# A change to a kernel

A Trainium2 kernel in raw Bass. Each change is traced through the code before it is run; then its result is given, and at the end why.

## The inputs

From the reference program:

~~~python
D_MODEL = 1024
BATCH = 1
SEQ = 256
DEPTH = 1
N_MEM = 256
D_MIX = D_MODEL
N_HEADS_A = 8
N_KV_A = 2
HEAD_DIM_A = 64
GQA_GROUP = N_HEADS_A // N_KV_A
WINDOW = 128
BLOCK = 128
NUM_BUCKETS = 32
MAX_EXACT = NUM_BUCKETS // 2
MAX_DISTANCE = 128
N_HEADS_B = 4
HEAD_DIM_B = 128
CHUNK = 128
CONV_WIDTH = 4
N_HEADS_X = 4
HEAD_DIM_X = D_MODEL // N_HEADS_X
N_GROUPS = 4
EXPERTS_PER_GROUP = 8
N_EXPERTS = N_GROUPS * EXPERTS_PER_GROUP
TOP_K = 2
D_EXPERT = 512
EPS = 1e-6
NEG_INF = -1e30
W_A_Q = N_HEADS_A * HEAD_DIM_A
W_A_KV = N_KV_A * HEAD_DIM_A
W_B = N_HEADS_B * HEAD_DIM_B
IN_WIDTHS = (W_A_Q, W_A_KV, W_A_KV, W_B, W_B, W_B, W_B, N_HEADS_B, N_HEADS_B)
D_IN = sum(IN_WIDTHS)
IN_SPLITS = tuple(int(c) for c in np.cumsum(IN_WIDTHS)[:-1])
kernel_name = 'hymba_swa_mlstm_hmoe_layer'
~~~

The reference program's inputs, by name, type and shape:

~~~text
x: float32 [1, 256, 1024]
mem: float32 [1, 256, 1024]
rel_bias_table: float32 [32, 8]
norm_mix: float32 [1, 1024]
w_in: float32 [1, 1024, 2824]
attn_sinks: float32 [1, 8]
conv_w: float32 [1, 4, 1, 1024]
conv_b: float32 [1, 1024]
gate_bias_i: float32 [1, 4]
gate_bias_f: float32 [1, 4]
mlstm_norm: float32 [1, 512]
w_out: float32 [1, 1024, 1024]
norm_cross: float32 [1, 1024]
norm_mem: float32 [1, 1024]
w_cq: float32 [1, 1024, 1024]
w_ck: float32 [1, 1024, 1024]
w_cv: float32 [1, 1024, 1024]
w_co: float32 [1, 1024, 1024]
norm_moe: float32 [1, 1024]
w_router_group: float32 [1, 1024, 4]
b_router_group: float32 [1, 4]
w_router_expert: float32 [1, 1024, 32]
b_router_expert: float32 [1, 32]
w_exp_gate: float32 [1, 32, 1024, 512]
w_exp_up: float32 [1, 32, 1024, 512]
w_exp_down: float32 [1, 32, 512, 1024]
norm_final: float32 [1024]
~~~

## The kernel

This version passes the check below. Parts that the changes do not touch are left out, as marked.

~~~python
from contextlib import ExitStack
import concourse.bass as bass
from concourse import mybir
F32 = mybir.dt.float32
I32 = mybir.dt.int32
ALU = mybir.AluOpType
ACT = mybir.ActivationFunctionType
AX_X = mybir.AxisListType.X
P = 128
T = 256
NT = T // P
D = 1024
KD = D // P
# ... lines 14 to 24 left out
RING = 6
# ... lines 26 to 28 left out
K_ID, K_TRIU, K_STRICT, K_MTS, K_MST, K_ONES, K_SLOT, K_RG, K_RE = (
    0, 128, 256, 384, 512, 640, 768, 896, 900)
K_ALL = 932
R_MIX, R_CROSS, R_MEM, R_MOE, R_MLSTM, R_CW, R_CB, R_ALL = 0, 8, 16, 24, 32, 36, 68, 76
B_ALL = 8 + 8 + 36
ORDER_OF_JOBS = """
    dve rows xT0a xT0b xT1a xT1b gates    act U0    dve bcum    act U1 bias    dve R0 R1
# ... lines 36 to 44 stand in the diff
        if word in ("dve", "act"):
# ... lines 46 to 56 stand in the diff
        out[name] = (bank, seen.get(bank, 0), last.get(bank))
        seen[bank] = seen.get(bank, 0) + 1
        freed[bank, by] = freed.get((bank, by), 0) + 1
        last[bank] = (by, freed[bank, by])
    return out, last
class Lane:
    def __init__(self, eng, chain):
        self.eng, self.chain, self.count, self.last = eng, chain, {}, None
    def did(self, ins, sem=None):
        sem = self.chain if sem is None else sem
        self.count[sem.name] = self.count.get(sem.name, 0) + 1
        ins.then_inc(sem, 1)
        self.last = (sem, self.count[sem.name])
    def settle(self):
        self.eng.wait_ge(*self.last)
def hymba_layer(nc, x, mem, rel_bias_table, w_in, w_out, w_cq, w_ck, w_cv, w_co, w_exp_gate, w_exp_up,
                w_exp_down, norm_final, vectors, biases, routers, const_tile, const_bands, out):
    jobs, last_of_bank = job_table()
    with ExitStack() as ctx:
        def sb(name, shape, dt=F32):
            return ctx.enter_context(nc.sbuf_tensor(name, shape, dt))
        def sem(name):
            return ctx.enter_context(nc.semaphore(name))
        ring = [sb(f"ring{i}", [P, 8, 512]) for i in range(RING)]
# ... lines 81 to 89 left out
        hT = take(2048).rearrange("p (k t) -> p k t", k=KD)
# ... lines 91 to 93 left out
        hmT = hvo_f[:, 0:2048].rearrange("p (k t) -> p k t", k=KD)
# ... lines 95 to 107 left out
        wg8 = take(64).rearrange("p (k c) -> p k c", k=KD)
        wr = take(8 * 36).rearrange("p (k c) -> p k c", k=KD)
        cst = take(K_ALL)
        vecs = take(R_ALL)
# ... lines 112 to 137 left out
        gbias, sinks, rbias = small[:, 0:8], small[:, 8:16], small[:, 16:52]
# ... lines 139 to 146 left out
        def c3(ap, a):
            return ap.rearrange("p (a b) -> p a b", a=a)
        ident = cst[:, K_ID:K_ID + 128]
        ones = cst[:, K_ONES:K_ONES + 128]
        def over(ap, n):
            return ap.unsqueeze(2).to_broadcast([ap.shape[0], ap.shape[1], n])
        def again(ap, m):
            return ap.unsqueeze(1).to_broadcast([ap.shape[0], m, ap.shape[1]])
        bank = [ctx.enter_context(nc.psum_tensor(f"bank{i}", [P, 512], F32)) for i in range(8)]
        skew = nc.dram_tensor("skew_dram", [HA, P, 384], F32, kind="Internal").ap()
        s_x = [sem(f"s_x{t}") for t in range(NT)]
        s_mem, s_rows, s_cst, s_small = sem("s_mem"), sem("s_rows"), sem("s_cst"), sem("s_small")
# ... lines 159 to 165 stand in the diff
        c_dve, c_act, c_pool, c_pe = sem("c_dve"), sem("c_act"), sem("c_pool"), sem("c_pe")
        s_mean, s_root = sem("s_mean"), sem("s_root")
# ... lines 168 to 179 left out
        s_sig, s_hb = sem("s_sig"), sem("s_hb")
        s_z, s_pe_a, s_pn = sem("s_z"), sem("s_pe_a"), sem("s_pn")
# ... lines 182 to 188 stand in the diff
            eng.wait_ge(s_filled[b], before + 1)
            return bank[b]
        def freed(name, by):
            assert (name, jobs[name][0], by) in JOBS
            return s_freed[jobs[name][0], by]
# ... lines 194 to 199 left out
        N_PL = len(places)
        HVO = 6
        gain_f = hvo_f[:, 0:1024]
        hT_f = hT.rearrange("p k t -> p (k t)")
        xe, gu = hT_f[:, 0:1024].rearrange("p (k s) -> p k s", k=KD), [hT_f[:, 1024:1536], hT_f[:, 1536:2048]]
# ... lines 205 to 217 left out
        lg, gx, gq, ohg, el, eq, oh1, oh2, sel, posr = (
            r3(36), r3(4), r3(4), r3(4), r3(32), r3(32), r3(32), r3(32), r3(32), r3(32))
        gmax, gsum, mr, e1, e2, rr, g1, g2 = (r3(1) for _ in range(8))
# ... lines 221 to 225 left out
        s_we = [[sem(f"s_we{i}_{h}") for h in range(2)] for i in range(N_PL)]
# ... lines 227 to 251 left out
        def load_half(sp, e, which, place, half):
# ... lines 253 to 255 left out
            dst = places[place % N_PL][:, 4 * half:4 * half + 4, :].rearrange("p a b -> p (a b)").rearrange("p (k n) -> p k n", k=k // 2)
            sp.dma_start(dst, src).then_inc(s_we[place % N_PL][half], 16)
        def reached(eng, sem_, n):
            if not isinstance(n, int) or n > 0:
                eng.wait_ge(sem_, n)
        ORDER = ((0, 0), (0, 1), (1, 0), (1, 1), (0, 2), (1, 2))
        LAP = N_PL // 2
        def moe_sync(sp):
            def load(pair, j, n, halves=(0, 1)):
# ... lines 265 to 277 stand in the diff
                    for half in range(2):
                        for jj in (j, j + 1):
                            if half == 0:
                                sem_, count = ((s_gu, 2 * G - 2), (s_down, G - 1), (s_gu, 2 * G - 1))[j // 2]
                                reached(sp, sem_, count)
# ... lines 283 to 285 left out
            with sp.Fori(1, 3) as r:
                for i in range(LAP):
                    one_pair(LAP * r + i + 1, LAP * r + i + 1, i)
            sp.wait_ge(s_cnt, 1)
            with sp.If(sp.value_load(cmaxi[0:1, 0:1], min_val=0, max_val=T) > SLOTS):
                with sp.Fori(1, BLOCKS) as blk:
                    sp.wait_ge(s_down, PAIRS * blk)
                    for j in range(6):
                        load(0, j, j)
                    with sp.Fori(0, 3) as r:
                        for i in range(LAP):
                            one_pair(PAIRS * blk + LAP * r + i + 1, LAP * r + i + 1, i)
                sp.wait_ge(s_down, PAIRS * BLOCKS - 1)
            sp.wait_ge(s_down, PAIRS - 1)
            sp.dma_start(gain_f, norm_final.partition_broadcast(P)).then_inc(s_gain, 16)
            for t in range(NT):
                for half in range(2):
                    cols = slice(half * 512, (half + 1) * 512)
# ... lines 304 to 311 stand in the diff
            did(nc.scalar.activation(rr, rr, ACT.Exp), s_route_e)
            def one_pair(G, blk, r=None, i=None, first=False):
                for e in range(2):
                    n = 2 * G + e + 1
                    act.wait_ge(s_gu, n)
                    act.wait_ge(s_t, n)
                    nc.scalar.copy(gu[e], bank[6][:, :]).then_inc(s_gue, 1)
                    act.wait_ge(s_t, n + 2)
                    g_t = bank[7][:, :].rearrange("p (f s) -> p f s", f=4)[:, :, 0:64]
                    nc.scalar.activation(E_f[e].rearrange("p (f s) -> p f s", f=4), g_t, ACT.Exp, scale=-1.0).then_inc(s_ee, 1)
                reached(act, s_down, G + 1)
                reached(act, s_comb, G)
                nc.scalar.copy(O[:, 0:512], bank[4][:, :])
                nc.scalar.copy(O[:, 512:1024], bank[5][:, :]).then_inc(s_o, 1)
            all_pairs(act, one_pair)
            nc.scalar.copy(mark[:, 0:1], ones[:, 0:1]).then_inc(s_all_o, 1)
            for t in range(NT):
                for half in range(2):
                    act.wait_ge(s_sum, 2 * t + half + 1)
                    cols = slice(half * 512, (half + 1) * 512)
                    did(nc.scalar.activation(xn[:, t, cols], x_sb[:, t, cols], ACT.Square, scale=D ** -0.5,
                                             accum_out=oms[:, 2 * t + half:2 * t + half + 1]), s_sq)
        def moe_pe(pe, open_job, close_job, transposes):
            pe.wait_ge(s_zero, 1)
            def clear_y(t):
                for i in (2 * t, 2 * t + 1):
# ... lines 338 to 358 stand in the diff
            nc.tensor.matmul(b[:, 0:32], strict, sel[:, 0, :], start=True, stop=True)
            nc.tensor.matmul(b[:, 32:64], ones, sel[:, 0, :], start=True, stop=False)
# ... lines 361 to 369 stand in the diff
                n = j if r is None else 6 * (i + 1) + j
                before = (10 if n % N_PL < 6 else 9) * blk
                lap = 0 if r is None else 3 * r
                pe.wait_ge(s_we[n % N_PL][half], 16 * (before + lap + n // N_PL + 1))
                return places[n % N_PL]
            def gather(G):
                reached(pe, s_pg, G + 1)
                for k in range(KD):
                    for t in range(NT):
                        mm = nc.tensor.matmul(bank[4 + k // 4][:, (k % 4) * P:(k % 4 + 1) * P], xn[:, t, k * P:(k + 1) * P],
                                              Pg[:, t, :], start=(t == 0), stop=(t == NT - 1))
                mm.then_inc(s_gat, 1)
            def gate_up(blk, r, i, e):
                for k in range(KD):
                    if k % 4 == 0:
                        w = [expert_half(blk, r, i, 2 * e + m, k // 4) for m in range(2)]
                    for half in range(2):
                        mm = nc.tensor.matmul(bank[6][64 * half:64 * half + 64, :], xe[:, k, 64 * e:64 * e + 64], w[half][:, k, :],
                                              start=(k == 0), stop=(k == KD - 1))
                mm.then_inc(s_gu, 1)
            def turn(G, e):
                reached(pe, s_gue, 2 * G + e + 1)
                reached(pe, s_h, 2 * G + e)
                for f in range(4):
                    mm = nc.tensor.transpose(bank[7][:, f * P:(f + 1) * P], gu[e][:, f * P:(f + 1) * P], ident)
                mm.then_inc(s_t, 1)
            def combine(t, half):
                return nc.tensor.matmul(bank[2 * t + half][:, :], ST[:, t * P:(t + 1) * P], O[:, half * 512:(half + 1) * 512],
# ... lines 398 to 400 left out
            def one_pair(G, blk, r=None, i=None, first=False):
# ... lines 402 to 406 left out
                turn(G, 0)
                gate_up(blk, r, i, 1)
                turn(G, 1)
                reached(pe, s_sg, G + 1)
                for t in range(NT):
                    mm = nc.tensor.transpose(bank[6][:, t * P:(t + 1) * P], Sg[:, t, :], ident)
# ... lines 413 to 422 left out
                for f in range(4):
                    if f % 2 == 0:
                        w = [expert_half(blk, r, i, 4 + e, f // 2)[:, :, :].rearrange("p a b -> p (a b)") for e in range(2)]
                    for half in range(2):
                        for e in range(2):
                            lo = f * 1024 + half * 512
                            mm = nc.tensor.matmul(bank[4 + half][64 * e:64 * e + 64, :], hE[e][:, f * 64:(f + 1) * 64],
# ... lines 430 to 433 left out
            pe.wait_ge(s_all_st, 1)
            for t in range(NT):
# ... lines 436 to 445 stand in the diff
            def wide(ap, n):
                return ap.to_broadcast([P, NT, n])
            def first_of(values, top, ranks, onehot):
                n = values.shape[2]
                tt(onehot, values, wide(top, n), ALU.is_equal)
                tt(onehot, onehot, again(ranks, NT), ALU.mult)
                did(V.tensor_reduce(mr, onehot, AX_X, ALU.max))
# ... lines 453 to 460 stand in the diff
            did(V.tensor_tensor(gx, lg[:, :, 0:4], wide(gmax, 4), ALU.subtract), s_route)
            first_of(lg[:, :, 0:4], gmax, ranks_g, ohg)
            did(V.tensor_scalar(ohg, ohg, 1.0, -NEG, ALU.subtract, ALU.mult))
            settle()
            for t in range(NT):
                did(V.tensor_tensor(c3(el[:, t, :], 4), c3(lg[:, t, 4:36], 4), over(ohg[:, t, :], EG), ALU.add))
# ... lines 467 to 470 left out
            did(V.scalar_tensor_tensor(eq, oh1, 2 * NEG, el, ALU.mult, ALU.add))
# ... lines 472 to 476 left out
            tt(sel, oh1, oh2, ALU.add, s_M)
            b = filled(dve, "pos")
            did(V.tensor_reduce(cmaxf, b[:, 64:96], AX_X, ALU.max))
            did(V.scalar_tensor_tensor(posr, c3(b[:, 0:64], 2), 1.0, sel, ALU.add, ALU.mult), s_pos)
            settle()
            did(V.tensor_scalar(posm[:, :, 0:NE], posr, -1.0, None, ALU.add))
            settle()
            def gates_and_blocks():
                for blk in range(1, BLOCKS + 1):
                    n = NE if blk < BLOCKS else 2
                    did(V.tensor_scalar(posm[:, :, blk * NE:blk * NE + n], posr[:, :, 0:n], -1.0 - blk * SLOTS, None, ALU.add))
                did(V.tensor_copy(cmaxi[:, :], cmaxf), s_cnt)
                dve.wait_ge(s_logit_e, 1)
                did(V.tensor_reduce(gsum, gq, AX_X, ALU.add))
                dve.wait_ge(s_route_e, 1)
                did(V.tensor_scalar(g1, rr, 1.0, None, ALU.add))
# ... lines 493 to 497 left out
                tt(oh1, oh1, wide(g1, 32), ALU.mult)
                tt(oh2, oh2, wide(g2, 32), ALU.mult)
                for blk in range(BLOCKS):
                    did(V.tensor_tensor(comb[:, :, blk * NE:(blk + 1) * NE], oh1, oh2, ALU.add))
                settle()
            slots = cst[:, K_SLOT:K_SLOT + 64]
            def select(G):
                for e in range(2):
                    for t in range(NT):
                        ins = V.tensor_scalar(Pg[:, t, 64 * e:64 * e + 64], slots, posm[:, t, bass.ds(2 * G + e, 1)], None, ALU.is_equal)
                ins.then_inc(s_pg, 1)
            def evacuate_gathered(G):
                reached(dve, s_gat, G + 1)
                for half in range(2):
                    ins = V.tensor_tensor(xe[:, 4 * half:4 * half + 4, :], c3(bank[4 + half][:, :], 4),
                                          over(vecs[:, R_MOE + 4 * half:R_MOE + 4 * half + 4], P), ALU.mult)
                ins.then_inc(s_xe, 1)
# ... lines 515 to 518 left out
            def one_pair(G, blk, r=None, i=None, first=False):
                step = [0]
                def chain(ins):
                    step[0] += 1
                    ins.then_inc(c_moe, 1)
# ... lines 524 to 527 left out
                for e in range(2):
                    for t in range(NT):
                        ins = V.tensor_scalar(Sg[:, t, 64 * e:64 * e + 64], slots, posm[:, t, bass.ds(2 * G + e, 1)],
                                              comb[:, t, bass.ds(2 * G + e, 1)], ALU.is_equal, ALU.mult)
                ins.then_inc(s_sg, 1)
                for e in range(2):
# ... lines 534 to 537 left out
                    turned = bank[7][:, :].rearrange("p (f s) -> p f s", f=4)
                    E4 = E_f[e].rearrange("p (f s) -> p f s", f=4)
                    chain(V.tensor_scalar(E_f[e], E_f[e], 1.0, None, ALU.add))
# ... lines 541 to 546 left out
                V.tensor_copy(ST, bank[6][:, 0:256]).then_inc(s_st, 1)
# ... lines 548 to 550 left out
            for t in range(NT):
                dve.wait_ge(s_y, t + 1)
                for half in range(2):
                    xs = x_sb[:, t, half * 512:(half + 1) * 512]
                    did(V.tensor_tensor(xs, xs, bank[2 * t + half][:, :], ALU.add), s_sum)
            dve.wait_ge(s_gain, 16)
            for t in range(NT):
                dve.wait_ge(s_sq, 2 * t + 2)
                did(V.scalar_tensor_tensor(ms[:, 8 + t:9 + t], oms[:, 2 * t:2 * t + 1], EPS, oms[:, 2 * t + 1:2 * t + 2],
                                           ALU.add, ALU.add), s_mean)
# ... lines 561 to 567 left out
        def _(sp):
            sp.dma_start(x_sb[:, 0, :], x[0, 0:P, :]).then_inc(s_x[0], 16)
            sp.dma_start(cst, const_tile).then_inc(s_cst, 16)
            sp.dma_start(x_sb[:, 1, :], x[0, P:T, :]).then_inc(s_x[1], 16)
            sp.dma_start(rows, vectors).then_inc(s_rows, 16)
            sp.dma_start(wg8, w_cols(w_in, C_G, 8)).then_inc(s_wgates, 16)
            sp.dma_start(small, biases.partition_broadcast(P)).then_inc(s_small, 16)
            front = [w_cols(w_in, C_QB, 512), w_cols(w_in, C_KB, 512), w_cols(w_in, C_QA, 512),
                     w_cols(w_in, C_KA, 256), w_cols(w_in, C_VB, 512), w_cols(w_in, C_OB, 512),
                     w_cols(w_ck, 0, 512), w_cols(w_ck, 512, 512), w_cols(w_cv, 0, 512),
                     w_cols(w_out, 0, 512), w_cols(w_out, 512, 512), w_cols(w_cq, 0, 512), w_cols(w_cq, 512, 512),
                     w_cols(w_cv, 512, 512), w_cols(w_co, 0, 512), w_cols(w_co, 512, 512)]
# ... lines 580 to 586 stand in the diff
                    sp.dma_start(table[0:32, :], rel_bias_table).then_inc(s_table, 16)
                    sp.dma_start(bands, const_bands).then_inc(s_table, 16)
                    sp.dma_start(mem_sb, mem[0].rearrange("(t p) d -> p t d", p=P)).then_inc(s_mem, 16)
                if q == 13:
                    sp.wait_ge(s_left, 1)
                    for half in range(2):
                        load_half(sp, 0, 0, 0, half)
                if q == 3:
                    sp.dma_start(wr, routers.rearrange("(k p) c -> p k c", p=P)).then_inc(s_router, 16)
            moe_sync(sp)
        @block.scalar
        def _(act):
            lane = Lane(act, c_act)
            did, settle = lane.did, lane.settle
            act.wait_ge(s_az, 1)
            did(nc.scalar.activation(az[:, 8:16], az[:, 0:8], ACT.Exp, scale=-1.0))
            settle()
            did(nc.scalar.activation(az[:, 0:8], az[:, 8:16], ACT.Ln, bias=1.0), s_l)
            def unit(n, dst):
                b = filled(act, f"U{n}")
                did(nc.scalar.copy(dst, b[:, :].rearrange("p (a b) -> p a b", a=2) if len(dst.shape) == 3 else b[:, :]),
                    freed(f"U{n}", "act"))
            def unit_done():
                settle()
                did(act.nop(), s_unit)
# ... lines 612 to 615 left out
            bk = filled(act, "bias")
            did(nc.scalar.copy(bias_sb, bk[0:8, 0:384]), freed("bias", "act"))
# ... lines 618 to 621 left out
            did(nc.scalar.activation(silu_e, y_f[:, 0:1024], ACT.Exp, scale=-1.0), s_silu_e)
# ... lines 623 to 632 left out
            did(nc.scalar.activation(em, em, ACT.Exp, scale=-1.0), s_em)
# ... lines 634 to 642 left out
            b6 = filled(act, "U6")
            did(nc.scalar.copy(kaT, b6[:, 0:256]))
            did(nc.scalar.copy(va, b6[:, 256:512].rearrange("p (t d) -> p t d", t=NT)), freed("U6", "act"))
# ... lines 646 to 654 left out
            b = filled(act, "kct")
            act.wait_ge(s_qk, 2)
            did(nc.scalar.copy(kct, b[:, :]), freed("kct", "act"))
            settle()
            did(act.nop(), s_kct)
# ... lines 660 to 663 left out
            def sigmoid_e(n, t):
                b = filled(act, f"U{n}")
                did(nc.scalar.activation(ob[:, t, :], b[:, :], ACT.Exp, scale=-1.0), freed(f"U{n}", "act"))
                settle()
                did(act.nop(), s_sig)
            sigmoid_e(9, 0)
            def pt_copy(name, dst):
                b = filled(act, name)
                did(nc.scalar.copy(dst, b[:, :]), freed(name, "act"))
# ... lines 673 to 675 left out
            did(act.nop(), s_pt)
            sigmoid_e(10, 1)
            def mix_a(t):
                b = filled(act, f"oA{t}")
                did(nc.scalar.copy(hT[:, 0:4, t * P:(t + 1) * P], b[:, :].rearrange("p (c i) -> p c i", c=4)),
                    freed(f"oA{t}", "act"))
                settle()
                did(act.nop(), s_mixA)
# ... lines 684 to 687 left out
            pt_copy("tA1a", PT_f[:, 0:512])
            pt_copy("tA1b", PT_f[:, 512:1024])
            unit(13, ckT[:, 4:6, :])
            pt_copy("tA1c", PT_f[:, 1024:1536])
            pt_copy("tA1d", PT_f[:, 1536:2048])
            settle()
            did(act.nop(), s_pt)
# ... lines 695 to 701 stand in the diff
            for t in range(NT):
                for half in range(2):
                    act.wait_ge(s_cm, 2 * t + half + 1)
                    b = filled(act, f"sX{t}{'ab'[half]}")
                    for g in range(2):
                        h = 2 * half + g
                        ins = nc.scalar.activation(
                            Z_f[:, (t * 4 + h) * 256:(t * 4 + h + 1) * 256], b[:, g * 256:(g + 1) * 256], ACT.Exp,
                            bias=cmax[:, t * 4 + h:t * 4 + h + 1], scale=DX ** -0.5,
                            accum_out=csum[:, t * 4 + h:t * 4 + h + 1])
                        did(ins, freed(f"sX{t}{'ab'[half]}", "act") if g else None)
                settle()
                did(act.nop(), s_cp)
# ... lines 715 to 717 left out
            for i in range(4):
                pt_copy(f"TX{i}", PT_f[:, i * 512:(i + 1) * 512])
                settle()
                did(act.nop(), s_cpt)
            for i in range(4):
                b = filled(act, f"oX{i}")
                did(nc.scalar.copy(hT[:, 2 * i:2 * i + 2, :], b[:, :].rearrange("p (c i) -> p c i", c=2)),
# ... lines 725 to 731 stand in the diff
                b, _, before = jobs[name]
                if before:
                    pe.wait_ge(s_freed[b, before[0]], before[1])
                return bank[b]
            def close_job(name, mm):
                mm.then_inc(s_filled[jobs[name][0]], 1)
            def slot(q):
                pe.wait_ge(s_ring[q % RING], 16 * (q // RING + 1))
                return ring[q % RING]
            def transposes(name, parts, n=128):
                b = open_job(name)
                for i, src in enumerate(parts):
                    mm = nc.tensor.transpose(b[:, i * n:(i + 1) * n], src, ident)
                close_job(name, mm)
            def unit_T(n, q, c0, src):
                w = slot(q)
                b = open_job(f"U{n}")
                for c in range(2):
                    for k in range(KD):
                        mm = nc.tensor.matmul(b[:, c * 256:(c + 1) * 256], w[:, k, c0 + c * 128:c0 + (c + 1) * 128],
                                              src[:, k, :], start=(k == 0), stop=(k == KD - 1))
                close_job(f"U{n}", mm)
                return mm
            def unit_N(n, q, t, src):
                w = slot(q)
                b = open_job(f"U{n}")
                for k in range(KD):
# ... lines 759 to 769 stand in the diff
            close_job("rows", nc.tensor.transpose(b[:, 0:R_ALL], rows, ident[0:R_ALL, 0:R_ALL]))
            for t in range(NT):
                pe.wait_ge(s_xn, t + 1)
                for half in range(2):
                    transposes(f"xT{t}{'ab'[half]}", [xn[:, t, (4 * half + k) * P:(4 * half + k + 1) * P] for k in range(4)])
            pe.wait_ge(s_hT, 4)
            pe.wait_ge(s_wgates, 16)
            b = open_job("gates")
            for t in range(NT):
                for k in range(KD):
                    mm = nc.tensor.matmul(b[:, t * 8:(t + 1) * 8], hT[:, k, t * P:(t + 1) * P], wg8[:, k, :],
                                          start=(k == 0), stop=(k == KD - 1))
            close_job("gates", mm)
            def row_of(name, diag, n):
                pe.wait_ge(s_diag, n)
                b = open_job(name)
                close_job(name, nc.tensor.matmul(b[:, :], ones, diag, start=True, stop=True))
            unit_T(0, 0, 0, hT)
            pe.wait_ge(s_logf, 1)
            b = open_job("bcum")
            for t in range(NT):
                nc.tensor.matmul(b[:, t * 4:(t + 1) * 4], cst[:, K_TRIU:K_TRIU + 128], lf[:, t * 4:(t + 1) * 4],
# ... lines 792 to 798 stand in the diff
            close_job("bias", nc.tensor.matmul(b[0:8, 0:384], table, bands, start=True, stop=True))
            row_of("R0", Dg[0], 1)
            row_of("R1", Dg[1], 2)
# ... lines 802 to 808 stand in the diff
                b = open_job(f"U{n}")
                for c in range(2):
                    for k in range(KD):
                        for half in range(2):
                            h = 4 * half + c0 + c
                            mm = nc.tensor.matmul(b[64 * half:64 * half + 64, c * 256:(c + 1) * 256],
                                                  w[:, k, h * DA:(h + 1) * DA], hT[:, k, :],
                                                  start=(k == 0), stop=(k == KD - 1))
# ... lines 817 to 823 stand in the diff
                nc.tensor.matmul(b[:, 0:256], w[:, k, 0:128], hT[:, k, :], start=(k == 0), stop=(k == KD - 1))
            for t in range(NT):
                for k in range(KD):
# ... lines 827 to 833 stand in the diff
                b = open_job(name)
                for c in range(4):
                    mm = nc.tensor.matmul(b[:, c * 128:(c + 1) * 128], qaT[64 * g:64 * g + 64, c, 0:P],
                                          kaT[64 * g:64 * g + 64, 0:P], start=True, stop=True)
                close_job(name, mm)
            def scores_b(t):
                b = open_job(f"sc{t}")
# ... lines 841 to 843 left out
                close_job(f"sc{t}", mm)
# ... lines 845 to 848 left out
            unit_N(7, 4, 0, hT)
            pe.wait_ge(s_memn, 1)
            for t in range(NT):
# ... lines 852 to 858 stand in the diff
                pe.wait_ge(s_unit, 4)
                if t:
                    pe.wait_ge(s_C, 1)
                    pe.wait_ge(s_q1, 1)
                b = open_job(f"num{t}")
# ... lines 864 to 869 left out
                close_job(f"num{t}", mm)
                b = open_job(f"den{t}")
# ... lines 872 to 876 left out
                close_job(f"den{t}", mm)
            numerator(0)
            def p_transposes(names, per):
                for i, name in enumerate(names):
                    transposes(name, [Z_f[:, (4 * i + j) * P:(4 * i + j + 1) * P] for j in range(4)])
# ... lines 882 to 888 stand in the diff
            for h in range(HB):
                mm = nc.tensor.matmul(b[:, h * P:(h + 1) * P], kct[:, h * P:(h + 1) * P], vb[:, 0, h * P:(h + 1) * P],
                                      start=True, stop=True)
            close_job("Cst", mm)
            b = open_job("nst")
            for h in range(HB):
                mm = nc.tensor.matmul(b[:, h:h + 1], kct[:, h * P:(h + 1) * P], w0[:, h:h + 1], start=True, stop=True)
            close_job("nst", mm)
            def scores_a1(i):
                name = f"sA1{'abcd'[i]}"
                b = open_job(name)
# ... lines 900 to 904 left out
                close_job(name, mm)
            def out_a(t):
                pe.wait_ge(s_pt, t + 1)
                b = open_job(f"oA{t}")
# ... lines 909 to 915 left out
                close_job(f"oA{t}", mm)
# ... lines 917 to 922 left out
            mix_b(0)
            pe.wait_ge(s_hmT, 4)
# ... lines 925 to 931 stand in the diff
            unit_T(13, 7, 0, hmT)
            transposes("tA1c", [Z_f[:, (8 + j) * P:(9 + j) * P] for j in range(4)])
# ... lines 934 to 940 stand in the diff
            pe.wait_ge(s_mixB, 2)
            for i, (q, t) in enumerate(((9, 0), (10, 0), (9, 1), (10, 1))):
                unit_N(19 + i, q, t, hT)
            def c_transposes(t):
                pe.wait_ge(s_x1n, t + 1)
                for half in range(2):
# ... lines 947 to 959 stand in the diff
                    name = f"sX{t}{'ab'[half]}"
                    b = open_job(name)
# ... lines 962 to 964 left out
                            mm = nc.tensor.matmul(b[:, g * 256:(g + 1) * 256], cqT[:, 2 * h + c, t * P:(t + 1) * P],
                                                  ckT[:, 2 * h + c, :], start=(c == 0), stop=(c == 1))
# ... lines 967 to 973 stand in the diff
                    pe.wait_ge(s_cpn, 2)
                transposes(f"TX{i}", [Z_f[:, (t * 4 + 2 * hp + g) * 256 + j * P:(t * 4 + 2 * hp + g) * 256 + (j + 1) * P]
                                      for g in range(2) for t in range(NT)])
            pe.wait_ge(s_unit, 6)
            for h in range(HX):
                pe.wait_ge(s_cpt, 2 * (h // 2) + 2)
                name = f"oX{h}"
                b = open_job(name)
# ... lines 982 to 986 left out
                                              start=(j == 0), stop=(j == NT - 1))
                close_job(name, mm)
# ... lines 989 to 996 stand in the diff
            nc.gpsimd.memset(mhalf, -0.5).then_inc(s_mhalf, 1)
            nc.gpsimd.memset(table, 1.0).then_inc(s_table1, 1)
# ... lines 999 to 1002 left out
            for i, (src, dst, lo, n) in enumerate(roots):
                pool.wait_ge(s_mean, i + 1)
                nc.gpsimd.tensor_tensor(dst[:, lo:lo + n], src[:, lo:lo + n], mhalf[:, 0:n], ALU.pow).then_inc(s_root, 1)
        @block.vector
        def _(dve):
            lane = Lane(dve, c_dve)
            did, settle = lane.did, lane.settle
            V = nc.vector
            def rms_rows(src, dst, lo, roots_before, data_sem, ready):
                for t in range(NT):
                    ready(t)
                    did(V.tensor_tensor_reduce(dst[:, t, :], src[:, t, :], src[:, t, :], 1.0, 0.0, ALU.mult, ALU.add,
                                               ss[:, lo + t:lo + t + 1]))
                    settle()
# ... lines 1017 to 1031 stand in the diff
            settle()
            to_feature_major("xT", hT, R_MIX, s_hT)
            dve.wait_ge(s_small, 16)
            b = filled(dve, "gates")
            did(V.tensor_tensor(c3(gl, 2), c3(b[:, 0:16], 2), again(gbias, 2), ALU.add), freed("gates", "dve"))
            settle()
            did(V.scalar_tensor_tensor(c3(az[:, 0:8], 2), c3(gl, 2)[:, :, 4:8], -1.0, c3(gl, 2)[:, :, 4:8], ALU.mult, ALU.max), s_az)
            dve.wait_ge(s_l, 1)
            did(V.scalar_tensor_tensor(c3(lf, 2), c3(gl, 2)[:, :, 4:8], 0.0, c3(az[:, 0:8], 2), ALU.min, ALU.subtract), s_logf)
            b = filled(dve, "bcum")
            did(V.tensor_copy(b_sb, b[:, 0:8]))
            did(V.tensor_copy(bL, b[:, 8:12]), freed("bcum", "dve"))
            settle()
            did(V.tensor_tensor(c3(a_sb, 2), c3(gl, 2)[:, :, 0:4], c3(b_sb, 2), ALU.subtract))
            settle()
            for t in range(NT):
                did(V.tensor_tensor(c3(Dg[t], 4), again(ident, 4), over(a_sb[:, 4 * t:4 * t + 4], P), ALU.mult), s_diag)
            dve.wait_ge(s_mem, 16)
            for t in range(NT):
                did(V.tensor_tensor_reduce(Z_f[:, 1024:2048], mem_sb[:, t, :], mem_sb[:, t, :], 1.0, 0.0, ALU.mult, ALU.add,
                                           ss[:, 2 + t:3 + t]))
                settle()
            did(V.tensor_scalar(ms[:, 2:4], ss[:, 2:4], 1.0 / D, EPS, ALU.mult, ALU.add), s_mean)
# ... lines 1055 to 1058 left out
            did(dve.nop(), s_memn)
            def conv(c0, n):
                dve.wait_ge(s_unit, n)
                for c in range(c0, c0 + 4):
                    did(V.tensor_scalar(y[:, c, :], u[:, c, 0:256], vecs[:, R_CW + c:R_CW + c + 1],
                                        vecs[:, R_CB + c:R_CB + c + 1], ALU.mult, ALU.add))
                for w in range(1, CONV):
                    settle()
                    for c in range(c0, c0 + 4):
                        did(V.scalar_tensor_tensor(y[:, c, :], u[:, c, w:w + 256],
                                                   vecs[:, R_CW + 8 * w + c:R_CW + 8 * w + c + 1], y[:, c, :],
                                                   ALU.mult, ALU.add))
                settle()
                did(dve.nop(), s_conv)
            def silu(c0, n, scale):
                yy = y_f[:, c0 * 256:(c0 + 4) * 256]
                dve.wait_ge(s_silu_e, n)
                did(V.tensor_scalar(silu_e, silu_e, 1.0, None, ALU.add))
# ... lines 1077 to 1079 left out
                did(V.scalar_tensor_tensor(yy, yy, scale, silu_e, ALU.mult, ALU.mult))
                settle()
                did(dve.nop(), s_qk)
            def row_max(t):
                b = filled(dve, f"R{t}")
# ... lines 1085 to 1162 left out
            def head_out(t, sig_done):
# ... lines 1164 to 1169 left out
                db = filled(dve, f"den{t}")
                dve.wait_ge(s_em, 1)
                h4 = slice(4 * t, 4 * t + 4)
                did(V.tensor_copy(dd[:, h4], db[:, 0:4]), freed(f"den{t}", "dve"))
# ... lines 1174 to 1180 left out
                did(V.tensor_tensor(c3(o, 4), c3(o, 4), over(dd[:, h4], P), ALU.mult))
                settle()
                did(V.tensor_tensor(o, o, nb[:, :], ALU.mult), freed(f"num{t}", "dve"))
# ... lines 1184 to 1186 left out
                did(V.tensor_reduce(hss[:, h4], c3(Dg[0], 4), AX_X, ALU.add))
                settle()
                did(V.tensor_scalar(hms[:, h4], hss[:, h4], 1.0 / DB, EPS, ALU.mult, ALU.add), s_mean)
                dve.wait_ge(s_root, 4 + t)
                did(V.tensor_tensor(c3(o, 4), c3(o, 4), over(hrs[:, h4], P), ALU.mult), s_hb)
            head_out(0, 1)
            b = filled(dve, "Cst")
            did(V.tensor_copy(Cs, b[:, :]), freed("Cst", "dve"))
            b = filled(dve, "nst")
            did(V.tensor_copy(n_sb, b[:, 0:4]), freed("nst", "dve"))
            settle()
            did(dve.nop(), s_C)
            dve.wait_ge(s_filled[jobs["tA0b"][0]], jobs["tA0b"][1] + 1)
# ... lines 1200 to 1204 left out
            def mix_b(t):
                name = f"hb{t}T"
                b = filled(dve, name)
                did(V.tensor_tensor(hT[:, 4:8, t * P:(t + 1) * P], c3(b[:, :], 4), over(vecs[:, R_MLSTM:R_MLSTM + 4], P),
                                    ALU.mult), freed(name, "dve"))
                settle()
                did(dve.nop(), s_mixB)
# ... lines 1212 to 1215 left out
            did(dve.nop(), s_left)
            def residual(n0, t):
                for half in range(2):
                    name = f"U{n0 + 2 * t + half}"
                    b = filled(dve, name)
                    xs = x_sb[:, t, half * 512:(half + 1) * 512]
# ... lines 1222 to 1228 stand in the diff
                    o = slice(t * 4 + 2 * half, t * 4 + 2 * half + 2)
                    did(V.tensor_reduce(cmax[:, o], c3(b[:, :], 2), AX_X, ALU.max))
                    settle()
                    did(V.tensor_scalar(cmax[:, o], cmax[:, o], -DX ** -0.5, None, ALU.mult), s_cm)
            for t in range(NT):
# ... lines 1234 to 1238 left out
                did(V.tensor_tensor(z, z, over(csum[:, o], 256), ALU.mult), s_cpn)
            def residual_co(t):
                residual(27, t)
# ... lines 1242 to 1248 stand in the diff
    import math
    import numpy as np
# ... lines 1251 to 1296 left out
~~~

## The check

Each version is built for the chip and then run in the instruction-level simulator with its race detector on. The run must end, and the outputs must be finite and agree with the reference within bounds. A version can fail by a data race, a semaphore race, a deadlock, NaN or inf, wrong values, a read of memory that it has not written, or a refusal by the build. The simulator fills memory that was never written with NaN and refuses most reads of bytes that still belong to an earlier tile.

## Change 1, to the kernel above

~~~diff
--- before.py
+++ after.py
@@ -36,9 +36,10 @@
     act U2    dve Mb0    act U3    dve Mb1    act U4 U5 U6    dve sA0a sA0b    act kct    dve sc0 sc1
     act U7    dve mT0a mT0b mT1a mT1b    act U8 U9    dve num0 den0    act tA0a tA0b U10
     dve Cst nst sA1a sA1b sA1c sA1d    act oA0    dve hb0T    act U11    dve num1 den1
-    act U12 tA1a tA1b U13 tA1c tA1d    dve hb1T    act U14 oA1 U15    dve U19 U20 U21 U22 cT0a cT0b
-    act U16    dve cT1a cT1b    act U23 U24 U25 U26 sX0a sX0b sX1a sX1b U17 U18 TX0 TX1 TX2 TX3
-    oX0 oX1 oX2 oX3    dve U27 U28 U29 U30 zT0a zT0b zT1a zT1b logit pos"""
+    act U12 tA1a tA1b U13 tA1c tA1d    dve hb1T    act U14 oA1 U15    dve U19 U20 U21 U22    act cT0a cT0b
+    U16    dve cT1a    act cT1b    U23 U24 U25 U26 sX0a sX0b sX1a sX1b U17 U18 TX0 TX1 TX2 TX3
+    oX0 oX1 oX2 oX3    dve U27 U28 U29 U30    act zT0a zT0b    dve logit0 zT1a    act zT1b
+    dve logit1 pos"""
 def list_jobs():
     turn, by, out = {True: 0, False: 0}, None, []
     for word in ORDER_OF_JOBS.split():
@@ -46,11 +47,12 @@
             by = word
             continue
         wide = word[0] in "UTx"
-        bank = {"logit": 4, "pos": 5}.get(word, turn[wide] % 4 + (0 if wide else 4))
+        bank = {"logit0": 4, "logit1": 5, "pos": 6}.get(word, turn[wide] % 4 + (0 if wide else 4))
         turn[wide] += 1
         out.append((word, bank, by))
     return out
 JOBS = list_jobs()
+LAST_UNIT = ["U1", "U3", "U5", "U6", "U8", "U10", "U12", "U14", "U16", "U21", "U22", "U24", "U26", "U18", "U29", "U30"]
 def job_table():
     seen, freed, last, out = {}, {}, {}, {}
     for name, bank, by in JOBS:
@@ -159,7 +161,6 @@
         s_table = sem("s_table")
         s_wgates, s_router = sem("s_wgates"), sem("s_router")
         s_ring = [sem(f"s_ring{i}") for i in range(RING)]
-        s_slot_used = sem("s_slot_used")
         s_filled = [sem(f"s_filled{i}") for i in range(8)]
         s_freed = {(i, e): sem(f"s_freed{i}_{e}") for i in range(8) for e in ("dve", "act")}
         s_skew, s_T = sem("s_skew"), sem("s_T")
@@ -182,7 +183,7 @@
         s_pt, s_mixA, s_mixB = sem("s_pt"), sem("s_mixA"), sem("s_mixB")
         s_hc, s_cm, s_cp, s_cpn, s_cpt, s_co = (
             sem("s_hc"), sem("s_cm"), sem("s_cp"), sem("s_cpn"), sem("s_cpt"), sem("s_co"))
-        s_x1n, s_x2n, s_hz = sem("s_x1n"), sem("s_x2n"), sem("s_hz")
+        s_x1n, s_x2n, s_hz, s_hc_act, s_hz_act = sem("s_x1n"), sem("s_x2n"), sem("s_hz"), sem("s_hc_act"), sem("s_hz_act")
         s_out = sem("s_out")
         def filled(eng, name):
             b, before, _ = jobs[name]
@@ -265,13 +266,14 @@
                 e, which = ORDER[j]
                 for half in halves:
                     load_half(sp, 2 * pair + e, which, n, half)
-            for n, sem_, count in ((1, s_slot_used, 11), (2, s_slot_used, 12), (3, s_slot_used, 13),
-                                   (5, s_slot_used, 14),
-                                   (4, s_slot_used, 14),
-                                   (6, s_slot_used, 14),
-                                   (7, s_co, 1),
-                                   (8, s_slot_used, 15), (9, s_slot_used, 16)):
-                sp.wait_ge(sem_, count)
+            for n, q in ((1, 10), (2, 11), (3, 12), (5, 13),
+                         (4, 13),
+                         (6, 13),
+                         (7, None), (8, 14), (9, 15)):
+                if q is None:
+                    sp.wait_ge(s_co, 1)
+                else:
+                    filled(sp, LAST_UNIT[q])
                 load(n // 6, n % 6, n)
             def one_pair(G, pair, i, first_j=0):
                 for j in range(first_j, 6, 2):
@@ -304,8 +306,10 @@
                     sp.wait_ge(s_outn, 2 * t + half + 1)
                     sp.dma_start(out[0, t * P:(t + 1) * P, cols], xn[:, t, cols]).then_inc(s_out, 16)
             sp.wait_ge(s_out, 64)
-        def moe_act(act, lane):
+        def moe_act(act, lane, evacuate):
             did, settle = lane.did, lane.settle
+            for name in ("zT0a", "zT0b", "zT1b"):
+                evacuate(name, hT, R_MOE, s_hz_act)
             act.wait_ge(s_route, 1)
             did(nc.scalar.activation(gq, gx, ACT.Exp), s_logit_e)
             act.wait_ge(s_route, 2)
@@ -338,21 +342,19 @@
                     before = last_of_bank[i]
                     pe.wait_ge(s_freed[i, before[0]], before[1])
                     nc.tensor.matmul(bank[i][:, :], zeros[:, 0:P], zeros, start=True, stop=True)
+            pe.wait_ge(s_router, 16)
             for t in range(NT):
                 pe.wait_ge(s_x2n, t + 1)
                 for half in range(2):
                     transposes(f"zT{t}{'ab'[half]}", [xn[:, t, (4 * half + k) * P:(4 * half + k + 1) * P] for k in range(4)])
-                if t == 0:
-                    clear_y(0)
-            pe.wait_ge(s_hz, 4)
-            pe.wait_ge(s_router, 16)
-            b = open_job("logit")
-            for t in range(NT):
+                pe.wait_ge(s_hz_act, (2, 3)[t])
+                if t:
+                    pe.wait_ge(s_hz, 1)
+                b = open_job(f"logit{t}")
                 for k in range(KD):
-                    mm = nc.tensor.matmul(b[:, t * 36:(t + 1) * 36], hT[:, k, t * P:(t + 1) * P], wr[:, k, :],
-                                          start=(k == 0), stop=(k == KD - 1))
-            close_job("logit", mm)
-            clear_y(1)
+                    mm = nc.tensor.matmul(b[:, 0:36], hT[:, k, t * P:(t + 1) * P], wr[:, k, :], start=(k == 0), stop=(k == KD - 1))
+                close_job(f"logit{t}", mm)
+            clear_y(0)
             pe.wait_ge(s_M, 1)
             b = open_job("pos")
             strict = cst[:, K_STRICT:K_STRICT + 128]
@@ -361,9 +363,8 @@
             nc.tensor.matmul(b[:, 32:64], strict, sel[:, 1, :], start=False, stop=True)
             nc.tensor.matmul(b[:, 64:96], ones, sel[:, 0, :], start=True, stop=False)
             close_job("pos", nc.tensor.matmul(b[:, 64:96], ones, sel[:, 1, :], start=False, stop=True))
-            for i in (6, 7):
-                before = last_of_bank[i]
-                pe.wait_ge(s_freed[i, before[0]], before[1])
+            clear_y(1)
+            pe.wait_ge(s_freed[7, last_of_bank[7][0]], last_of_bank[7][1])
             for i in range(2):
                 pe.nop().then_inc(s_t, 1)
             def expert_half(blk, r, i, j, half):
@@ -436,10 +437,10 @@
                 for half in range(2):
                     mm = combine(t, half)
                 mm.then_inc(s_y, 1)
-        def moe_dve(dve, lane, rms_rows, to_feature_major):
+        def moe_dve(dve, lane, rms_rows, evacuate):
             did, settle = lane.did, lane.settle
             V = nc.vector
-            to_feature_major("zT", hT, R_MOE, s_hz)
+            evacuate("zT1a", hT, R_MOE, s_hz)
             def tt(o, a, b, op, sem_=None):
                 did(V.tensor_tensor(o, a, b, op), sem_)
                 settle()
@@ -453,8 +454,9 @@
                 settle()
                 tt(onehot, onehot, wide(mr, n), ALU.is_equal)
             ranks_g, ranks_e = cst[:, K_RG:K_RG + 4], cst[:, K_RE:K_RE + 32]
-            b = filled(dve, "logit")
-            did(V.tensor_tensor(lg, c3(b[:, 0:72], 2), again(rbias, NT), ALU.add), freed("logit", "dve"))
+            for t in range(NT):
+                b = filled(dve, f"logit{t}")
+                did(V.tensor_tensor(lg[:, t, :], b[:, 0:36], rbias, ALU.add), freed(f"logit{t}", "dve"))
             settle()
             did(V.tensor_reduce(gmax, lg[:, :, 0:4], AX_X, ALU.max))
             settle()
@@ -580,7 +582,7 @@
             assert len(front) == FRONT
             for q, src in enumerate(front):
                 if q >= RING:
-                    sp.wait_ge(s_slot_used, q - RING + 1)
+                    filled(sp, LAST_UNIT[q - RING])
                 sp.dma_start(ring[q % RING][:, :, 0:src.shape[2]], src).then_inc(s_ring[q % RING], 16)
                 if q == 0:
                     sp.wait_ge(s_table1, 1)
@@ -695,7 +697,19 @@
             unit(14, ckT[:, 6:8, :])
             mix_a(1)
             unit(15, cv[:, 0, 0:512])
+            def evacuate(name, dst, r, data_sem):
+                t, half = int(name[2]), "ab".index(name[3])
+                b = filled(act, name)
+                for k in range(4):
+                    ins = nc.scalar.activation(dst[:, 4 * half + k, t * P:(t + 1) * P], b[:, k * P:(k + 1) * P], ACT.Copy,
+                                               scale=vecs[:, r + 4 * half + k:r + 4 * half + k + 1])
+                    did(ins, freed(name, "act") if k == 3 else None)
+                settle()
+                did(act.nop(), data_sem)
+            evacuate("cT0a", hT, R_CROSS, s_hc_act)
+            evacuate("cT0b", hT, R_CROSS, s_hc_act)
             unit(16, cv[:, 1, 0:512])
+            evacuate("cT1b", hT, R_CROSS, s_hc_act)
             for i in range(4):
                 unit(23 + i, cqT[:, 2 * i:2 * i + 2, :])
             unit_done()
@@ -725,7 +739,7 @@
                     freed(f"oX{i}", "act"))
             settle()
             did(act.nop(), s_co)
-            moe_act(act, lane)
+            moe_act(act, lane, evacuate)
         @block.tensor
         def _(pe):
             def open_job(name):
@@ -759,11 +773,6 @@
                     mm = nc.tensor.matmul(b[:, :], src[:, k, t * P:(t + 1) * P], w[:, k, :],
                                           start=(k == 0), stop=(k == KD - 1))
                 close_job(f"U{n}", mm)
-            def used_after(name, slots=1):
-                b, before, _ = jobs[name]
-                pe.wait_ge(s_filled[b], before + 1)
-                for _ in range(slots):
-                    pe.nop().then_inc(s_slot_used, 1)
             pe.wait_ge(s_cst, 16)
             pe.wait_ge(s_rows, 16)
             b = open_job("rows")
@@ -792,7 +801,6 @@
                                  start=True, stop=True)
             close_job("bcum", nc.tensor.matmul(b[:, 8:12], ones, lf[:, 0:4], start=True, stop=True))
             unit_T(1, 0, 256, hT)
-            used_after("U1")
             pe.wait_ge(s_table1, 1)
             pe.wait_ge(s_table, 32)
             b = open_job("bias")
@@ -802,7 +810,6 @@
             unit_T(2, 1, 0, hT)
             row_of("Mb0", Dg[0], 3)
             unit_T(3, 1, 256, hT)
-            used_after("U3")
             row_of("Mb1", Dg[1], 4)
             def unit_qa(n, c0):
                 w = slot(2)
@@ -817,7 +824,6 @@
                 close_job(f"U{n}", mm)
             unit_qa(4, 0)
             unit_qa(5, 2)
-            used_after("U5")
             w = slot(3)
             b = open_job("U6")
             for k in range(KD):
@@ -827,7 +833,6 @@
                     mm = nc.tensor.matmul(b[:, 256 + t * P:256 + (t + 1) * P], hT[:, k, t * P:(t + 1) * P],
                                           w[:, k, 128:256], start=(k == 0), stop=(k == KD - 1))
             close_job("U6", mm)
-            used_after("U6")
             pe.wait_ge(s_unit, 3)
             for g in range(2):
                 name = f"sA0{'ab'[g]}"
@@ -852,7 +857,6 @@
                 for half in range(2):
                     transposes(f"mT{t}{'ab'[half]}", [mem_sb[:, t, (4 * half + k) * P:(4 * half + k + 1) * P] for k in range(4)])
             unit_N(8, 4, 1, hT)
-            used_after("U8")
             unit_N(9, 5, 0, hT)
             def numerator(t):
                 pe.wait_ge(s_P, t + 1)
@@ -882,7 +886,6 @@
             pe.wait_ge(s_pn, 1)
             p_transposes(["tA0a", "tA0b"], 4)
             unit_N(10, 5, 1, hT)
-            used_after("U10")
             pe.wait_ge(s_vw, 1)
             pe.wait_ge(s_kct, 1)
             b = open_job("Cst")
@@ -925,7 +928,6 @@
             unit_T(11, 6, 0, hmT)
             numerator(1)
             unit_T(12, 6, 256, hmT)
-            used_after("U12")
             pe.wait_ge(s_pn, 2)
             transposes("tA1a", [Z_f[:, j * P:(j + 1) * P] for j in range(4)])
             transposes("tA1b", [Z_f[:, (4 + j) * P:(5 + j) * P] for j in range(4)])
@@ -934,7 +936,6 @@
             transposes("tA1d", [Z_f[:, (12 + j) * P:(13 + j) * P] for j in range(4)])
             mix_b(1)
             unit_T(14, 7, 256, hmT)
-            used_after("U14")
             out_a(1)
             unit_N(15, 8, 0, hmT)
             pe.wait_ge(s_mixA, 2)
@@ -947,13 +948,11 @@
                     transposes(f"cT{t}{'ab'[half]}", [xn[:, t, (4 * half + k) * P:(4 * half + k + 1) * P] for k in range(4)])
             c_transposes(0)
             unit_N(16, 8, 1, hmT)
-            used_after("U16", 3)
             c_transposes(1)
-            pe.wait_ge(s_hc, 4)
+            pe.wait_ge(s_hc, 1)
+            pe.wait_ge(s_hc_act, 3)
             for i, (q, c) in enumerate(((11, 0), (11, 256), (12, 0), (12, 256))):
                 unit_T(23 + i, q, c, hT)
-                if c:
-                    used_after(f"U{23 + i}")
             pe.wait_ge(s_unit, 5)
             for t in range(NT):
                 for half in range(2):
@@ -967,7 +966,6 @@
                     close_job(name, mm)
             unit_N(17, 13, 0, hmT)
             unit_N(18, 13, 1, hmT)
-            used_after("U18")
             for i in range(4):
                 j, hp = i % 2, i // 2
                 if i == 0:
@@ -989,8 +987,6 @@
             pe.wait_ge(s_co, 1)
             for i, (q, t) in enumerate(((14, 0), (15, 0), (14, 1), (15, 1))):
                 unit_N(27 + i, q, t, hT)
-                if t:
-                    used_after(f"U{27 + i}")
             moe_pe(pe, open_job, close_job, transposes)
         @block.gpsimd
         def _(pool):
@@ -1017,15 +1013,17 @@
                     did(V.tensor_scalar(ms[:, lo + t:lo + t + 1], ss[:, lo + t:lo + t + 1], 1.0 / D, EPS, ALU.mult, ALU.add), s_mean)
                     dve.wait_ge(s_root, roots_before + t + 1)
                     did(V.tensor_scalar(dst[:, t, :], src[:, t, :], rs[:, lo + t:lo + t + 1], None, ALU.mult), data_sem)
+            def evacuate(name, dst, r, data_sem):
+                t, half = int(name[2]), "ab".index(name[3])
+                b = filled(dve, name)
+                did(V.tensor_tensor(dst[:, 4 * half:4 * half + 4, t * P:(t + 1) * P], c3(b[:, :], 4),
+                                    over(vecs[:, r + 4 * half:r + 4 * half + 4], P), ALU.mult), freed(name, "dve"))
+                settle()
+                did(dve.nop(), data_sem)
             def to_feature_major(names, dst, r, data_sem):
                 for t in range(NT):
-                    for half in range(2):
-                        name = names + f"{t}{'ab'[half]}"
-                        b = filled(dve, name)
-                        did(V.tensor_tensor(dst[:, 4 * half:4 * half + 4, t * P:(t + 1) * P], c3(b[:, :], 4),
-                                            over(vecs[:, r + 4 * half:r + 4 * half + 4], P), ALU.mult), freed(name, "dve"))
-                        settle()
-                        did(dve.nop(), data_sem)
+                    for half in "ab":
+                        evacuate(f"{names}{t}{half}", dst, r, data_sem)
             rms_rows(x_sb, xn, 0, 0, s_xn, lambda t: dve.wait_ge(s_x[t], 16))
             b = filled(dve, "rows")
             did(V.tensor_copy(vecs, b[:, 0:R_ALL]), freed("rows", "dve"))
@@ -1222,7 +1220,7 @@
                     did(V.tensor_tensor(xs, xs, b[:, :], ALU.add), freed(name, "dve"))
                 settle()
             rms_rows(x_sb, xn, 4, 5, s_x1n, lambda t: residual(19, t))
-            to_feature_major("cT", hT, R_CROSS, s_hc)
+            evacuate("cT1a", hT, R_CROSS, s_hc)
             for t in range(NT):
                 for half in range(2):
                     b = filled(dve, f"sX{t}{'ab'[half]}")
@@ -1242,7 +1240,7 @@
                 if t == 0:
                     did(V.memset(zeros, 0.0), s_zero)
             rms_rows(x_sb, xn, 6, 7, s_x2n, residual_co)
-            moe_dve(dve, lane, rms_rows, to_feature_major)
+            moe_dve(dve, lane, rms_rows, evacuate)
 _INS = ["x", "mem", "rel_bias_table", "w_in", "w_out", "w_cq", "w_ck", "w_cv", "w_co",
         "w_exp_gate", "w_exp_up", "w_exp_down", "norm_final"]
 def constants():
~~~

### Trace

1. The hunks, in order.
- Job list: cT0a, cT0b, cT1b, zT0a, zT0b, zT1b move to act. `logit` splits into logit0 (bank 4) and logit1 (bank 5), and pos goes to bank 6.
- `LAST_UNIT`: a new list of 16 unit names.
- `s_slot_used` removed; `s_hc_act`, `s_hz_act` added.
- `moe_sync`: waits become `filled(sp, LAST_UNIT[q])` or `s_co`.
- `moe_act`: evacuates zT0a, zT0b, zT1b into hT first.
- `moe_pe`: router product per t, clears moved, `s_hz_act` waits 2 then 3, `s_hz` wait 1; the bank 6 wait is dropped and the bank 7 wait kept.
- `moe_dve`: evacuates only zT1a, then adds logit0 and logit1.
- Front loader: ring waits through `LAST_UNIT`.
- Scalar block: new `evacuate` with `ACT.Copy`, four activations a job.
- Tensor block: `used_after` and its calls removed; `s_hc` 1 and `s_hc_act` 3 replace 4.
- Vector block: `evacuate` factored out, cT1a only.

2. Ring waits. Do the names match the old counts? Old increments: U1, U3, U5, U6, U8, U10, U12, U14 give 8; U16 gives 3 more, 11; U24 12, U26 13, U18 14, U29 15, U30 16. Old waits of 11, 12, 13, 14, 15, 16 map to q 10 (U22), 11 (U24), 12 (U26), 13 (U18), 14 (U29), 15 (U30). Slots 9 and 10 are read by U19/U21 and U20/U22, so U21 and U22 are the last readers. The wait is `eng.wait_ge(s_filled[b], before + 1)`, and `close_job` puts that increment on the last matmul of the unit. The Trainium skill's TensorE page states that matmuls complete in program order, so the reads are over. The increments come from PE alone. Closed.

3. Bank numbers. The rule is `turn[wide] % 4 + (0 if wide else 4)`, with wide only for names starting U, T or x. Narrow jobs by index: rows 0, gates 1, bcum 2, bias 3, R0 4, R1 5, Mb0 6, Mb1 7, sA0a 8, sA0b 9, kct 10, sc0 11, sc1 12, mT0a to mT1b 13 to 16, num0 17, den0 18, tA0a 19, tA0b 20, Cst 21, nst 22, sA1a to sA1d 23 to 26, oA0 27, hb0T 28, num1 29, den1 30, tA1a to tA1d 31 to 34, hb1T 35, oA1 36, cT0a 37, cT0b 38, cT1a 39, cT1b 40, sX0a to sX1b 41 to 44, oX0 to oX3 45 to 48, zT0a 49, zT0b 50, logit0 51, zT1a 52, zT1b 53, logit1 54, pos 55.

   `turn[wide] += 1` also runs for the names with a fixed bank. So zT0a is bank 5, zT0b 6, logit0 4 (forced), zT1a 52 % 4 + 4 = 4, zT1b 5, logit1 5 (forced), pos 6 (forced). Thus logit0 and zT1a follow each other directly on bank 4.

4. Cross-attention evacuation. cT0a is bank 5, cT0b 6, cT1a 7, cT1b 4. PE issues c_transposes(0), U16, c_transposes(1). ACT takes cT0a, cT0b, U16, cT1b, then U23, which is the same order. DVE takes cT1a. PE then needs `s_hc` 1 (one nop on DVE) and `s_hc_act` 3 (three nops on ACT). Could an hT write precede PE's reads for U19 to U22? The cT transposes come after those units on PE, and `filled` waits for them. `vecs` was written by DVE long before the `s_x1n` signal that precedes cT0a. Closed.

5. Is the ACT copy legal? It reads fp32 PSUM, writes fp32 SBUF and takes a `[128,1]` scale from SBUF. The ScalarE page of the Trainium skill lists scale as an immediate or a per-partition pointer, and its tables page gives Copy its own operand handling. `settle` waits on the last counted semaphore, `s_freed[b, "act"]`, whose only incrementer is ACT. No fault shows here.

6. Router section, t = 0. PE fills zT0a (bank 5, previous oX0 freed by act) and zT0b (bank 6, oX1 by act). ACT evacuates both after `s_co`, giving `s_hz_act` = 2. PE passes that wait and opens logit0: bank 4, previous job oX3, freed by act. The matmuls read hT columns 0 to 127 for k 0 to 7, all written. `close_job("logit0", mm)` raises `s_filled[4]`.

   In numbers: bank 4 jobs before logit0 are the narrow indices 0, 4, ..., 48, thirteen of them. After logit0, `s_filled[4]` = 14.

7. Router section, t = 1. `transposes("zT1a", ...)` calls `open_job`, which waits on `last[4]` as it stood at that job. That entry belongs to logit0, freed by dve. The dve-freed jobs on bank 4 are rows, R0, sA0a, sc1, mT1b, sA1b, hb0T: 7. logit0 is the eighth. PE therefore waits for `s_freed[4, "dve"]` >= 8, with the value at 7.

   Can DVE supply the eighth? Its `moe_dve` begins with `evacuate("zT1a", hT, R_MOE, s_hz)`. Its first line, `filled(dve, name)`, waits for `s_filled[4]` >= 14 + 1 = 15. The value is 14, and the fifteenth increment is the close of zT1a, which PE has not begun. The release of logit0, `did(V.tensor_tensor(lg[:, t, :], b[:, 0:36], rbias, ALU.add), freed(f"logit{t}", "dve"))`, stands later in the same DVE program.

   So PE waits for DVE to free logit0, and DVE waits for PE to fill zT1a. Might another engine raise either semaphore? `s_filled[4]` is incremented only by PE's `close_job`, and `s_freed[4, "dve"]` only by DVE's evacuations. Nothing breaks the cycle.

8. Other engines at that point. ACT has finished zT0b and waits in `evacuate("zT1b")` for bank 5. SP has U29 and U30 filled, so it loads on and later waits for expert progress. Neither helps. PE reaches none of `s_hz`, logit1, clear_y or pos.

9. The remaining places. zT1b on bank 5 follows zT0a (act) and logit1 follows zT1b (act), which would be ordered. pos on bank 6 follows zT0b. The first gate_up into bank 6 after pos would be ordered through DVE's later select and `s_pg`, since the reads of pos come before it. The bank 7 wait names the last job there, oX2, already freed. clear_y uses banks 0 to 3, whose last jobs are U27 to U30, freed by DVE. These would hold.

10. Weighing. The ring waits and the cross-attention split close, and no earlier race or unwritten read appears in the printed lines. The cycle of step 7 does not depend on timing: the job order puts logit0 before zT1a on bank 4, while DVE consumes zT1a before logit0. The forecast is a hang at the second token tile of the router transposes, with PE in `open_job("zT1a")` and DVE in `filled(dve, "zT1a")`.

Verdict before the run: it deadlocks (chance of passing: 2 in 100).

### Result

The version deadlocked.

~~~text
DeadlockException: Deadlock detected!
simulate(): machine quiescent with 28 timeline(s) still parked — deadlock:
  core 0 I-120: parked on SemWait { wait: SyncWait { sync_type: semaphore, id: 232, ant_name: Some("s_gu"), wait_mode: sem_ge_imm, wait_value: Some(1), wait_reg: None }, receive_overhead_ns: 0 }
  core 0 I-1928: parked on SemWait { wait: SyncWait { sync_type: semaphore, id: 131, ant_name: Some("s_freed4_dve"), wait_mode: sem_ge_imm, wait_value: Some(8), wait_reg: None }, receive_overhead_ns: 29 }
  core 0 I-3439: parked on SemWait { wait: SyncWait { sync_type: semaphore, id: 145, ant_name: Some("s_mean"), wait_mode: sem_ge_imm, wait_value: Some(10), wait_reg: None }, receive_overhead_ns: 35 }
[cut]
~~~

## Trying a fix

Step 7 found this fault: I-1928 parked on s_freed4_dve at 8 is PE in open_job("zT1a"), awaiting logit0's release. DVE must release logit0 before it asks for zT1a, as ORDER_OF_JOBS already lists them; this leaves the banks and the ACT/DVE split unchanged.

~~~diff
--- before.py
+++ after.py
@@ -441,4 +441,8 @@
             did, settle = lane.did, lane.settle
             V = nc.vector
+            def add_logit(t):
+                b = filled(dve, f"logit{t}")
+                did(V.tensor_tensor(lg[:, t, :], b[:, 0:36], rbias, ALU.add), freed(f"logit{t}", "dve"))
+            add_logit(0)
             evacuate("zT1a", hT, R_MOE, s_hz)
             def tt(o, a, b, op, sem_=None):
@@ -455,7 +459,5 @@
                 tt(onehot, onehot, wide(mr, n), ALU.is_equal)
             ranks_g, ranks_e = cst[:, K_RG:K_RG + 4], cst[:, K_RE:K_RE + 32]
-            for t in range(NT):
-                b = filled(dve, f"logit{t}")
-                did(V.tensor_tensor(lg[:, t, :], b[:, 0:36], rbias, ALU.add), freed(f"logit{t}", "dve"))
+            add_logit(1)
             settle()
             did(V.tensor_reduce(gmax, lg[:, :, 0:4], AX_X, ALU.max))
~~~

logit0 needs only the first tile, so DVE can raise s_freed[4, "dve"] to 8 before PE opens zT1a; the zT1a release then makes 9, in table order. The later jobs on banks 5 and 6 follow released ones. The new risk is the earlier write of lg, whose storage is left out: it now precedes the last transposes of xn. A shared region seems unlikely, so passing is expected. Chance of passing: 88 in 100.

The patched version passed the check.

The pass confirms that the cycle is gone and that the earlier write of `lg` draws no complaint in the simulator; its left-out storage was a guess in the forecast. The patched version was not run on a chip. The patch cures the fault. It keeps `logit0` and `zT1a` on bank 4, so PE still cannot start the `zT1a` transposes before DVE's `logit0` add is done. The bank rule is another place to mend: bank 7, last used by `oX2`, stood free for `zT1a`.

## Why change 1 failed

The deciding rule is in the code: `open_job` makes PE wait until the bank's previous job is released, so an engine that reads two jobs of one bank has to take them in the order in which PE fills them. Before the change there was one `logit`, filled after every zT job and read after them, so both orders agreed. A chip would hang too by the same semaphore waits (not run).

The trace in hindsight. Step 7 decided it, on the bank numbers of step 3, and both hold. The result settles that PE parks on that wait. Since the patched version alters only the order of DVE's program and keeps every bank, its pass also clears, in the simulator, the ring waits of step 2, the split evacuation of steps 4 and 5, and the orderings that step 9 gives for banks 5, 6 and 7 and for `clear_y`. The failing run had stopped before those of step 9.

To carry over. When jobs sharing PSUM banks are split, reordered or given other banks, or when a reader's order changes, recompute every job's bank and predecessor, then compare the order in which PE fills them with the order in which each consumer reads them. If one engine reads a bank's later job before the job that it must free first, the two engines deadlock.
